# A change to a kernel

A Trainium2 kernel in raw Bass. Each change is traced through the code before it is run; then its result is given, and at the end why.

## The inputs

From the reference program:

~~~python
D_MODEL = 2048
BATCH = 1
SEQ = 256
DEPTH = 1
GRID_W = 64
CTX_LEN = 256
D_MIX = D_MODEL
D_ATTN = D_MIX // 2
D_RWKV = D_MIX - D_ATTN
HEAD_DIM = 64
N_HEADS_A = D_ATTN // HEAD_DIM
N_KV_HEADS = 4
GQA_GROUP = N_HEADS_A // N_KV_HEADS
WINDOW = 128
BLOCK = 128
BAND = BLOCK + 2 * WINDOW
ROPE_BASE = 10000.0
RWKV_HEAD = 64
N_HEADS_R = D_RWKV // RWKV_HEAD
D_DECAY_LORA = max(32, int(round(1.8 * D_RWKV ** 0.5 / 32)) * 32)
D_AAA_LORA = max(32, int(round(1.8 * D_RWKV ** 0.5 / 32)) * 32)
D_GATE_LORA = max(32, int(round(0.6 * D_RWKV ** 0.8 / 32)) * 32)
D_FF = -(-(8 * D_MODEL) // (3 * 256)) * 256
NORM_EPS = 1e-6
LNX_EPS = 64e-5
MASK_VALUE = -1e30
ATTN_SPLITS = (D_ATTN, N_KV_HEADS * HEAD_DIM, N_KV_HEADS * HEAD_DIM)
RWKV_SPLITS = (D_RWKV, D_RWKV, D_RWKV, D_DECAY_LORA, D_DECAY_LORA, D_AAA_LORA, D_AAA_LORA, D_GATE_LORA)
D_IN_ATTN = sum(ATTN_SPLITS)
D_IN_RWKV = sum(RWKV_SPLITS)
D_IN = D_IN_ATTN + D_IN_RWKV
F32 = jnp.float32
DEPTH_2 = 2
def setup_inputs(seed=0):
    out = dict(first_inputs(seed))
    for name, value in second_inputs(seed + 1).items():
        if name != "x":
            out[name + "_2"] = value
    return out
def setup_inputs(seed=0):
    import zlib
    import numpy as np
    out = dict(_drawn_inputs(seed))
    spreads = {}
    factors = {'attn_sink': 8.0,
     'k_a': 4.019,
     'lnx_g': 7.203,
     'lnx_b': 8.0,
     'norm_b_2': 8.0,
     'mem_norm_g_2': 8.0,
     'kv_norm_g_2': 8.0,
     'final_norm_g_2': 2.727}
    for name, (base, spread) in spreads.items():
        noise = np.random.default_rng([zlib.crc32(name.encode()), seed]).standard_normal(out[name].shape)
        drawn = base * np.exp(spread * noise) if base else spread * noise
        out[name] = jnp.asarray(drawn.astype(out[name].dtype))
    for name, factor in factors.items():
        out[name] = (out[name] * factor).astype(out[name].dtype)
    return out
~~~

## The kernel

This version passes the check below. Parts that the changes do not touch are left out, as marked.

~~~python
import itertools
from collections import Counter
from contextlib import ExitStack
import numpy as np
import concourse.bass as bass
from concourse import mybir
F32 = mybir.dt.float32
F32R = mybir.dt.float32r
ALU = mybir.AluOpType
ACT = mybir.ActivationFunctionType
AX = mybir.AxisListType
MUL, ADD, SUB, MAX = ALU.mult, ALU.add, ALU.subtract, ALU.max
# ... lines 13 to 18 left out
SEMAPHORES = (
# ... lines 20 to 31 left out
    + ["pre_mm", "pre_s", "pre_v", "pre_g", "inv_mm", "inv_v", "inv_s", "ld_inv", "zero_v", "xbd_s", "xbd_g", "adv_mm", "adv_s", "adv_v"]
# ... lines 33 to 55 left out
def weight_stream():
# ... lines 57 to 59 left out
    for i, w in enumerate((f"mem{lay}", n, kg) for lay in range(2) for n in range(8) for kg in range(4)):
# ... lines 61 to 73 left out
    for k0, k1 in ((0, 4), (4, 8), (8, 11)):
        if k0 == 0:
            in_turns("ffn1", 0, "ffn3", 0)
        for j in range(max(1, 2 * k0), 2 * k1):
            for i, w in enumerate((name, j, kg) for name in ("ffn1", "ffn3") for kg in range(4)):
# ... lines 79 to 101 left out
    for j, (name, nt, kg) in enumerate(names):
# ... lines 103 to 109 left out
EARLY_LOADS = {GATE + i: (at, free) for i, (at, free) in enumerate((
    (2, ("pre_mm", (7, "v"))), (3, ("pre_v", (7, "bh"))), (4, ("inv_mm", (7, 5, 1, "Xt"))), (5, ("inv_mm", (7, 5, 1, "T1"))),
    (0, ("adv_mm", (7, "U"))), (1, ("adv_mm", (5, "Z")))))}
EARLY_SPLITS = {GATE + i: free for i, free in enumerate((
# ... lines 114 to 171 left out
class Program:
    own_sem = None
    end_sem = None
    def __init__(self, mem, io, out, sems, table, e=None):
        self.A, self.io, self.out, self.sems, self.table = mem.__getitem__, io, out, sems, table
# ... lines 177 to 179 left out
        self.ps = self.A("ps")
        self.names()
    def sig(self, name, key, by=1):
        self.count[name] += by
        if self.live:
            assert self.table[name, key] == self.count[name], (name, key)
        else:
            assert (name, key) not in self.table, (name, key)
            self.table[name, key] = self.count[name]
        return self.sems[name]
# ... lines 190 to 196 left out
    def own(self):
# ... lines 198 to 212 left out
    def X(self, b):
        return self.ps[:, 4 + b, :]
    def G(self, b):
        return self.ps[:, b, :]
    def pair(self, b):
        return self.ps[:, b:b + 2, :].rearrange("p b n -> p (b n)")
# ... lines 219 to 221 left out
    def names(self):
        A = self.A
# ... lines 224 to 259 left out
        for n in ("lw", "t", "u", "Pinv"):
# ... lines 261 to 265 left out
        for p in range(2):
            q = {n: A(n + str(p)).rearrange("p (x c n) -> p x c n", x=2, c=8) for n in
                 ("ar", "AKA", "Xt", "X", "BT")}
# ... lines 269 to 288 left out
    def schedule(self):
# ... lines 290 to 308 left out
        both = [(fb, 0, "B", 128 * fb, "both", 0) for fb in range(2)]
# ... lines 310 to 337 left out
        for n, g in enumerate(outs):
# ... lines 339 to 342 left out
        for part, (k0, k1) in enumerate(((0, 4), (4, 8), (8, 11))):
# ... lines 344 to 376 left out
        before = None
# ... lines 378 to 433 left out
        at = T * (R % 2) if R >= 10 else 0
# ... lines 435 to 445 left out
    def gemm(self, name, nt, kgs, outs, frees, ev, w=256, kbase=0, norm=None):
# ... lines 447 to 451 left out
        for b, at in enumerate(job.banks):
# ... lines 453 to 455 left out
        for at, kg in enumerate(kgs):
# ... lines 457 to 473 left out
    def low(self, job):
        return self.ps[:, job.banks[0]:job.banks[0] + 2, T:2 * T]
    def high(self, job):
        return self.ps[:, job.banks[0]:job.banks[0] + 2, 0:T]
# ... lines 478 to 520 left out
    def tokens(self, n, first=0):
        f, b = (64 * (ck - first) for ck in self.chunks(n))
        return slice(f, f + 64), slice(b + 63, b - 1 if b else None, -1)
# ... lines 524 to 591 left out
    def inv_bank(self, s):
        return self.ps[:, 5 + 2 * s, :]
    def t_bank(self, s):
        return self.ps[:, 4 + 2 * s, 0:256]
    def x_bank(self, s):
        return self.ps[:, 4 + 2 * s, 256:512]
    def own_half(self, n, lv, s, d):
        X = self.A(f"X{n % 2}")[HALF[d], 512 * s:512 * s + 512].rearrange("p (c m) -> p c m", c=8)
        own = self.XD[HALF[d], s, :, 32 * d:32 * d + 32].rearrange("p c (b n) -> p c b n", n=2 ** lv)
        return own, self.even(X, lv)
# ... lines 602 to 664 left out
    def then_rotate(self, g):
        for i, _ in enumerate(g):
# ... lines 667 to 698 left out
        for tiles, after in groups:
# ... lines 700 to 723 left out
        before = None
        for tiles, after in groups:
# ... lines 726 to 802 left out
    def with_split(self, g, k):
        self.used_before = dict(self.used)
        for i, _ in enumerate(g):
# ... lines 806 to 812 left out
    def with_last_mix(self, name, heads):
        steps = 10 if name == "w_out_b" else 6
        for i, _ in enumerate(heads):
# ... lines 816 to 830 left out
SL = [slice(64 * c, 64 * c + 64) for c in range(8)]
HALF = (slice(0, 64), slice(64, 128))
class Tensor(Program):
# ... lines 834 to 891 left out
    def products(self, t, job, outs, w, kg, begun, final):
# ... lines 893 to 897 left out
        for kc in range(4):
            for n, (bi, off, kind, c0, acts, tb) in enumerate(outs):
# ... lines 900 to 912 left out
                if kind[0] == "W":
# ... lines 914 to 917 left out
                    else:
                        r = slice(128 * tb, 128 * tb + 128)
# ... lines 920 to 927 left out
                else:
                    o = self.G(job.banks[bi])[:, off:off + w]
                    r = slice(128 * tb, 128 * tb + 128)
                    pairs = [(o, ah[:, r], hi[:, kc, :]), (o, ah[:, r], lo[:, kc, :]), (o, al[:, r], hi[:, kc, :])]
                for m, (o, x, y) in enumerate(pairs):
# ... lines 933 to 951 left out
    def attn(self):
        def scores(j):
            c, qb = divmod(j, 2)
            for half, r in enumerate(HALF):
# ... lines 956 to 959 left out
            for half, r in enumerate(HALF):
# ... lines 961 to 969 left out
        def products(j):
# ... lines 971 to 976 left out
            for k in range(4):
                for half, r in enumerate(HALF):
# ... lines 979 to 1001 left out
        o = self.G(2)[:, 0:64].rearrange("p (b c h) -> p b c h", b=4, c=8)
        yield
        for c in range(8):
            self.wait_ge("kk_s", ("sq", c))
            for b in range(4):
                m = self.e.matmul(o[:, b, c, :], squares[:, c % 2, 128 * b:128 * b + 128], self.blk[:, ::64], start=True, stop=True)
            m.then_inc(self.sig("kk_mm", c), 1)
            yield
        yield from range(2)
    def key_scales(self):
        squares = self.A("sq")
        for c in range(8):
            self.bank(2 + c % 2, "kk_v", ("kk", c))
            self.wait_ge("kk_s", ("wide", c))
            for b in range(4):
                m = self.e.transpose(self.G(2 + c % 2)[:, 128 * b:128 * b + 128], squares[:, c % 4, 128 * b:128 * b + 128], self.ident)
            m.then_inc(self.sig("kk_mm", ("in", c)), 1)
            yield
    def bonus_a(self, c, k):
        aup = self.A("aup")
        self.bank(k, "out_s", (c, "th"))
        self.bank(k + 1, "out_s", (c, "th"))
        for d, h in enumerate(HALF):
            m = self.e.matmul(self.ps[:, k + d, 0:256], aup[h, 128 * c:128 * c + 128], self.wdad[h, 1, 256:512],
                              start=True, stop=True, skip_group_check=True)
        m.then_inc(self.sig("out_mm", (c, "a")), 1)
    def bonus_v(self, c, k):
        gup, gup2 = self.A("gup"), self.A("gup2")
        self.bank(k, "out_v", (c, "gated"))
        self.bank(k + 1, "out_v", (c, "bonus"))
        o = self.ps[:, k, 0:256]
        self.wait_ge("ld_gup", 1)
        self.wait_ge("ev_v", (("w_gd", 0, 0), ("g", 1)))
        self.e.matmul(o, gup[:, 128 * c:128 * c + 128], self.gd[:, 0, :], start=True, stop=False)
        self.e.matmul(o, gup2[96:128, 128 * c:128 * c + 128], self.gd[96:128, 1, :], start=False, stop=True).then_inc(self.sig("out_mm", (c, "gate")), 1)
        self.wait_ge("out_v", (c, "rk3"))
        self.e.matmul(self.ps[:, k + 1, 0:256], self.blk, self.rk[:, c % 4, :], start=True, stop=True).then_inc(self.sig("out_mm", (c, "rk")), 1)
    def two_banks(self, k, name, key):
        self.bank(k, name, key)
        self.bank(k + 1, name, key)
        return self.ps[:, k:k + 2, :].rearrange("p x (c n) -> p x c n", c=8)
    def pre_lw(self, n, k):
        wup, wd = self.A("wup"), self.A("lora")[:, 0, 64 * n:64 * n + 64]
        self.wait_ge("kk_s", "lora")
        self.wait_ge("ld_rwkv", 3)
        self.two_banks(k, "pre_v", (n, "lw1"))
        for j in range(2):
            for h in HALF:
                m = self.e.matmul(self.ps[h, k + j, :], wd[h, :], wup[h, 512 * j:512 * j + 512], start=True, stop=True)
        m.then_inc(self.sig("pre_mm", (n, "lw")), 1)
    def pre_ab(self, n, k):
        aup, ad = self.A("aup"), self.own_blocks(n // 4)[:, 128 * (n % 4):128 * (n % 4) + 128]
        self.two_banks(k, "pre_v", (n, "ab1"))
# ... lines 1055 to 1062 stand in the diff
        self.wait_ge("pre_s", (n, "lw"))
        self.by_blocks(k, self.A("lw"), self.rwc[:, 384:512], (n, "L"))
    def by_feature(self, o, lhs, rhs, name, key):
        for c in range(8):
            for s, r in enumerate(HALF):
                for d, h in enumerate(HALF):
                    m = self.e.matmul(o[h, s, c, :], lhs(r, s, d, c), rhs(r, s, d, c), start=True, stop=True)
        m.then_inc(self.sig(name, key), 1)
    def turned(self, k, src, key):
        for c in range(8):
            at = 128 * (c % 4)
            m = self.e.transpose(self.ps[:, k + c // 4, at:at + 128], src[:, 128 * c:128 * c + 128], self.ident)
        m.then_inc(self.sig("pre_mm", key), 1)
    def pre_v(self, n, k):
        for c in range(4):
            self.wait_ge("ev_v", (("w_v", c, 0), 1))
        self.wait_ge("pre_s", (n, "vb"))
        self.two_banks(k, "pre_s", (n, "vt"))
        self.turned(k, self.A("lw"), (n, "v"))
    def pre_k(self, n, k):
        self.two_banks(k, "pre_s", (n, "kt"))
        self.wait_ge("pre_v", (n, "kh"))
        self.turned(k, self.A("t"), (n, "k"))
    def pre_b(self, n, k):
        self.two_banks(k, "pre_s", (n, "btok"))
        self.wait_ge("pre_v", (n, "bh"))
        self.turned(k, self.A("u"), (n, "b"))
    def pre_bt(self, n, k):
        bh, ar = self.joint["u"], self.sets[n % 2]["ar"]
        o = self.two_banks(k, "pre_v", (n, "BT"))
        self.wait_ge("pre_v", (n, "ar1"))
# ... lines 1094 to 1101 stand in the diff
        self.by_feature(o, lambda r, s, d, c: kh[r, d, c, :], lambda r, s, d, c: ar[r, d, c, :], "pre_mm", (n, "ak"))
    def both_ar(self, n, r, d, c):
        a, b = sorted((AR_AT[n % 2] + 64 * (8 * d + c), ARR_AT + 512 * c + 128 * (n % 2) + 64 * d))
        return self.A("all")[r, a:2 * b - a].rearrange("p (x m) -> p x m", x=2)[:, :, 0:64]
    def two_products(self, n, half, k, lhs, key):
        o = self.ps[:, k:k + 2, :].rearrange("p s (c m) -> p s c m", c=4)
        for c in range(4 * half, 4 * half + 4):
            for s, r in enumerate(HALF):
                for d, h in enumerate(HALF):
                    m = self.e.matmul(o[h, s, c % 4, :], lhs[r, d, c, :], self.both_ar(n, r, d, c), start=True, stop=True)
        m.then_inc(self.sig("pre_mm", key), 1)
    def pre_bt2(self, n, half, k):
        self.two_banks(k, "pre_v", (n, f"bt2{half}"))
        self.wait_ge("pre_v", (n, "ar1"))
        self.wait_ge("pre_v", (n, "arr1"))
        self.two_products(n, half, k, self.joint["u"], (n, f"bt2{half}"))
    def pre_ak2(self, n, half, k):
        self.two_banks(k, "pre_v", (n, f"ak2{half}"))
        self.two_products(n, half, k, self.joint["t"], (n, f"ak2{half}"))
    def inv_t1(self, n, lv, s):
        q, o = self.sets[n % 2], self.t_bank(s).rearrange("p (a m) -> p a m", a=4)
        self.wait_ge("xbd_s", (n, lv, s))
        self.wait_ge("xbd_g", (n, lv, s))
        if lv == 1:
            self.wait_ge("pre_v", (n, "BT" if n < 4 else "bt21"))
        for c in range(8):
            m = self.e.matmul(o[HALF[c % 2], c // 2, :], q["BT"][:, s, c, :], self.XD[:, s, c, :], start=True, stop=True)
        m.then_inc(self.sig("inv_mm", (n, lv, s, "T1")), 1)
    def inv_x(self, n, lv, s):
        q, o = self.sets[n % 2], self.x_bank(s).rearrange("p (a m) -> p a m", a=4)
        self.wait_ge("inv_s", (n, lv - 1, s))
        self.wait_ge("inv_v", (n, lv, s, "T1"))
        for c in range(8):
            m = self.e.matmul(o[HALF[c % 2], c // 2, :], q["Xt"][:, s, c, :], self.T1[:, s, c, :], start=True, stop=True)
        m.then_inc(self.sig("inv_mm", (n, lv, s, "x")), 1)
    def inv_xt(self, n, lv, s):
        X, o = self.A(f"X{n % 2}")[:, 512 * s:512 * s + 512], self.inv_bank(s)
        if lv:
            self.wait_ge("inv_v", (n, lv, s, "x"))
        else:
            self.wait_ge("pre_v", (n, "X"))
            self.wait_ge("pre_s", (n, "X"))
            if n:
                self.wait_ge("inv_s", (n - 1, 5, s))
        for a in range(4):
            m = self.e.transpose(o[:, 128 * a:128 * a + 128], X[:, 128 * a:128 * a + 128], self.ident)
        m.then_inc(self.sig("inv_mm", (n, lv, s, "Xt")), 1)
    def adv_av(self, n, k):
        q = self.sets[n % 2]
        if n == 7:
            for s in range(2):
                self.wait_ge("inv_s", (7, 5, s))
        self.r_out = o = self.two_banks(k, "adv_s", (n, "R"))
        self.wait_ge("pre_v", (n, "AKA" if n < 4 else "ak21"))
        self.wait_ge("pre_s", (n, "vt"))
        for s in range(2):
            for c in range(8):
                for d, h in enumerate(HALF):
                    m = self.e.matmul(o[HALF[c % 2], d, 4 * s + c // 2, :], q["AKA"][h, s, c, :], q["vtok"][h, c, s, :],
# ... lines 1161 to 1163 left out
    def adv_r(self, n, k):
        q, Z, o = self.sets[n % 2], self.joint["Z"], self.r_out
        if n:
            self.wait_ge("adv_v", (n - 1, "z"))
            for crossed in range(2):
                for c in range(8):
                    for s, r in enumerate(HALF):
                        d = s ^ crossed
                        m = self.e.matmul(o[HALF[c % 2], d, 4 * s + c // 2, :], q["ar"][r, d, c, :], Z[r, d, c, :],
# ... lines 1173 to 1178 left out
    def adv_u(self, n, k):
        q, R = self.sets[n % 2], self.joint["R"]
        o = self.two_banks(k, "adv_s", (n, "U"))
# ... lines 1182 to 1184 left out
        for s in range(2):
            for a in range(4):
                for t, r in enumerate(HALF):
                    for d, h in enumerate(HALF):
                        m = self.e.matmul(o[h, t, 4 * s + a, :], q["Xt"][r, s, 2 * a + d, :], R[r, d, 4 * s + a, :], start=True, stop=True)
        m.then_inc(self.sig("adv_mm", (n, "U")), 1)
    def by_token(self, o, lhs, rhs, first, last):
        for c in range(8):
            for d, h in enumerate(HALF):
                for s, r in enumerate(HALF):
                    m = self.e.matmul(o[r, d, c, :], lhs(h, s, c), rhs(h, s, c), start=first and c == 0, stop=last, skip_group_check=True)
# ... lines 1196 to 1204 left out
    def adv_z(self, n, k):
        o = self.two_banks(k, "adv_v", (n, "z1" if n else "z"))
        self.wait_ge("pre_s", (n, "kt"))
        self.by_token(o, self.tokens_of(n, "ktok"), self.tokens_of(n, "vtok"), True, False)
        self.wait_ge("pre_s", (n, "btok"))
        self.wait_ge("adv_s", (n, "U"))
        self.by_token(o, self.tokens_of(n, "btok"), self.solved, False, True).then_inc(self.sig("adv_mm", (n, "Z")), 1)
    def adv_yz(self, n, k):
        q, Z = self.sets[n % 2], self.joint["Z"]
        self.y_out = o = self.two_banks(k, "adv_s" if n < 6 else "adv_v", (n, "y"))
        for c in range(8):
            for d in range(2):
                for r in HALF:
# ... lines 1218 to 1225 left out
    def out_mean(self, p):
# ... lines 1227 to 1238 left out
        for j in range(4):
            at = slice(128 * j, 128 * j + 128)
# ... lines 1241 to 1346 left out
    def dil_head(self, ms, c, h, last):
        at = lambda m: self.ring[m % len(self.ring)]
# ... lines 1349 to 1353 left out
        for qb in range(2):
# ... lines 1355 to 1357 left out
            b = self.pair(6) if qb else self.X(1 - ob)
# ... lines 1359 to 1381 left out
class Scalar(Program):
    own_sem, end_sem = "own_s", "end_s"
    def act(self, out, in_, func, **kw):
        return self.e.activation(out, in_, func, **kw)
    def begin(self):
        self.wait_ge("ld_const", 0)
        self.act(self.tm[0][:, 0:32], self.cst("c", 32), ACT.Tanh, scale=0.5).then_inc(self.sig("silu_s", 0), 1)
# ... lines 1389 to 1411 left out
        bank, group = (self.X(2), 3) if r < 3 else (self.X(0), 7)
# ... lines 1413 to 1416 left out
    def rooted(self, out, in_, scale, i):
        return self.act(out, in_, ACT.Sqrt, scale=scale, bias=self.cst("eps", 2)[:, i:i + 1])
# ... lines 1419 to 1434 left out
    def silu(self, again, half):
        at = slice(1024 * half, 1024 * half + 1024)
        self.wait_ge("ld_c2" if again else "ld_c", 0)
        self.act(self.silu_half[again][:, at], self.silu_in[:, at], ACT.Tanh, scale=0.5).then_inc(self.sig("silu_s", ("rows", again, half)), 1)
# ... lines 1439 to 1459 left out
    def ev_shift2(self, job, dst, c, f):
        self.wait_ge("mm", job.n)
        self.wait_ge("gain_v", "ts")
        for fb in range(2):
            self.act(dst[:, c + fb, :], self.G(job.banks[fb]), ACT.Copy,
                     scale=self.ts_rem[:, f + fb:f + fb + 1]).then_inc(self.sig("own_part", (job.key, fb)), 1)
    def rope_raw(self, R, bank, off, w, scale, key):
        if R >= 4:
            self.wait_ge("rope_v", (R - 4, "add"))
        self.act(self.tm[R % 4], self.G(bank)[:, off:off + w], ACT.Copy, scale=scale).then_inc(self.sig("ev_s", key), 1)
# ... lines 1470 to 1485 left out
    def ev_r(self, job, n):
        self.wait_ge("mm", job.n)
        self.wait_fence(self.hb_free)
        for fb in range(2):
            f = 2 * n + fb
            self.act(self.rT[:, f, :], self.G(job.banks[0])[:, 256 * fb:256 * fb + 256], ACT.Copy,
                     scale=self.ts_rem[:, f:f + 1]).then_inc(self.sig("own_part", (job.key, fb)), 1)
    def ev_gd(self, job):
        self.wait_ge("mm", job.n)
        self.wait_ge("ada_end", BY_PE[-1])
        for fb in range(2):
            self.act(self.gd[:, fb, :], self.G(job.banks[0])[:, 256 * fb:256 * fb + 256], ACT.Copy,
                     scale=self.ts_rem[:, 26 + fb:27 + fb]).then_inc(self.sig("own_part", (job.key, fb)), 1)
    def gd_gates(self):
        key = ("w_gd", 0, 0)
        for fb in range(2):
            self.wait_ge("ev_v", (key, fb - 1))
            self.act(self.gd[:, fb, :], self.gd[:, fb, :], ACT.Tanh, scale=0.5).then_inc(self.sig("own_part", (key, "t", fb)), 1)
    def attn(self):
        def context(j):
# ... lines 1506 to 1510 left out
            self.act(self.pbuf[j % 2][:, :, 256:512], self.ps[:, 4:6, 256:512], ACT.Copy).then_inc(self.sig("at_s", (j, "c")), 1)
        def soft(j):
            c, p, k = j // 2, self.pbuf[j % 2], 8 * (j % 8)
            self.wait_ge("at_v", (j, "nm"))
            for half in range(2):
                self.act(p[:, half, :], p[:, half, :], ACT.Exp, bias=self.cols[:, k + 2 + half:k + 3 + half],
# ... lines 1517 to 1519 left out
            self.act(es, es, ACT.Exp).then_inc(self.sig("at_s", (j, "es")), 1)
# ... lines 1521 to 1548 left out
    def rwkv_lora(self):
        self.wait_ge("ev_v", (("w_wa", 0, 0), 1))
        self.wait_ge("mod_v", LATE - 1)
        f, b = (self.wdad[h].rearrange("p l (o n) -> p l o n", o=2) for h in HALF)
        to_f, to_b = (self.A("lora")[h].rearrange("p l (o n) -> p l o n", o=2) for h in HALF)
# ... lines 1554 to 1558 left out
        for i in range(2):
            a, to = self.wdad[:, 1, 256 * i:256 * i + 256], self.own_blocks(i).rearrange("p (k x n) -> p x k n", k=4, x=2)
            for x in range(2):
                v = (a[:, ::-1] if x else a).rearrange("p (k n) -> p k n", k=4)
                self.act(to[:, x], v, ACT.Copy, scale=self.blk[:, 64 * x:64 * x + 1]).then_inc(
# ... lines 1564 to 1567 left out
    def key_norms(self):
        self.wait_fence(self.hb_free)
        for c in range(8):
            if c >= 2:
                self.wait_ge("kk_mm", c - 2)
            self.act(self.A("sq2")[:, c % 2, :], self.kT[:, c, :], ACT.Square, scale=self.cst("k_k", 8)[:, c:c + 1]).then_inc(self.sig("kk_s", ("sq", c)), 1)
            yield
        yield
        inverse = self.A("inv")
        flat = inverse.rearrange("p b c h -> p (b c h)")
        self.wait_ge("kk_v", "max")
        self.act(flat, flat, ACT.Sqrt).then_inc(self.sig("kk_s", "rt"), 1)
        yield
        for c in range(4):
            self.key_scale(c)
        yield
    def key_scales(self):
        for c in range(8):
            if 2 <= c < 6:
                self.wait_ge("kk_mm", ("in", c - 2))
                self.key_scale(c + 2)
            yield
    def key_scale(self, c):
        self.wait_ge("kk_v", "rc")
        self.act(self.A("sq")[:, c % 4, :].rearrange("p (b h n) -> p b h n", b=4, h=2),
                 self.A("inv")[:, :, c, :].unsqueeze(3).to_broadcast([128, 4, 2, 64]), ACT.Copy).then_inc(self.sig("kk_s", ("wide", c)), 1)
    def bonus_begin(self):
        self.wait_ge("pre_mm", self.last_pre(7))
        self.e.dma_start(self.A("gup"), self.io["g_up"][0:128, :]).then_inc(self.sig("ld_gup", 0, 16), 16)
        self.e.dma_start(self.A("gup2")[96:128, :], self.io["g_up"][128:160, :]).then_inc(self.sig("ld_gup", 1, 16), 16)
        self.wait_ge("pre_mm", (7, "ab"))
        self.wait_ge("pre_v", (7, "arr1"))
        self.wait_ge("inv_mm", (6, 5, 1, "T1"))
    def bonus_a(self, c, k):
        self.wait_ge("out_mm", (c, "a"))
        if c >= 2:
            self.wait_ge("out_v", (c - 2, "rk0"))
        for d in range(2):
            at = 32 + 8 * d + c
            self.act(self.th[:, c % 2, d, :], self.ps[:, k + d, 0:256], ACT.Tanh, bias=self.cols[:, at:at + 1],
                     scale=0.5).then_inc(self.sig("out_s", (c, "th" if d else "th0")), 1)
    def bonus_k(self, c):
        rk = self.rk[:, c % 4, :]
        self.wait_ge("out_v", (c, "rk0"))
        self.act(rk, rk, ACT.Identity, scale=self.cols[:, 16 + c:17 + c], bias=self.cols[:, 24 + c:25 + c]).then_inc(self.sig("out_s", (c, "rk1")), 1)
    def bonus_v(self, c, k):
        self.wait_ge("out_mm", (c, "gate"))
        self.act(self.A(f"gate{c // 4}")[:, c % 4, :], self.ps[:, k, 0:256], ACT.Copy, scale=self.cst("lnx_g", 8)[:, c:c + 1]).then_inc(self.sig("out_s", (c, "gate")), 1)
    def wait_done(self, n):
        if n < 2:
            self.wait_ge("at_mm", (15, "o"))
        else:
            self.wait_ge("adv_mm", self.last_adv(n - 2))
    def pre_lw(self, n, k):
        lw = self.A("lw")
        self.wait_ge("pre_v", (n, "lw1"))
        self.act(lw, lw, ACT.Tanh, scale=0.5).then_inc(self.sig("pre_s", (n, "lw0")), 1)
        self.wait_ge("pre_s", (n, "lw0"))
        self.act(lw, lw, ACT.Identity, scale=-0.5 * DECAY, bias=self.A("hk")[:, 16:17]).then_inc(self.sig("pre_s", (n, "lw")), 1)
    def pre_ab(self, n, k):
        t = self.A("t")
# ... lines 1629 to 1641 stand in the diff
        v = self.joint["lw"]
        self.act(v[:, 0], self.vT[:, :, 64 * n:64 * n + 64], ACT.Copy).then_inc(self.sig("pre_s", (n, "vf")), 1)
        self.act(v[:, 1], self.vT[:, :, self.tokens(n)[1]], ACT.Copy).then_inc(self.sig("pre_s", (n, "vb")), 1)
    def pre_v(self, n, k):
        self.wait_ge("pre_mm", (n, "v"))
        self.wait_done(n)
        self.act(self.A(f"vtok{n % 2}"), self.pair(k), ACT.Copy).then_inc(self.sig("pre_s", (n, "vt")), 1)
    def pre_k(self, n, k):
        self.wait_ge("pre_mm", (n, "k"))
        self.act(self.A(f"ktok{n % 2}"), self.pair(k), ACT.Copy).then_inc(self.sig("pre_s", (n, "kt")), 1)
    def pre_x(self, n, k):
        if n >= 2:
            self.wait_ge("inv_mm", (n - 2, 5, 1, "Xt"))
        elif n == 0:
            self.wait_ge("mm", TILES[GATE - 1].n)
        self.act(fc16(self.A(f"X{n % 2}"))[:, :, 1::2], self.rwc[:, 224:256].unsqueeze(1).to_broadcast([128, 16, 32]),
                 ACT.Copy).then_inc(self.sig("pre_s", (n, "X")), 1)
    def pre_b(self, n, k):
        self.wait_ge("pre_mm", (n, "b"))
        self.act(self.A(f"btok{n % 2}"), self.pair(k), ACT.Copy).then_inc(self.sig("pre_s", (n, "btok")), 1)
    def inv_xt(self, n, lv, s):
        Xt = self.A(f"Xt{n % 2}")[:, 512 * s:512 * s + 512]
        if lv < 5:
            if lv:
                self.wait_ge("inv_v", (n, lv, s, "x"))
            else:
                self.wait_ge("pre_v", (n, "X"))
                self.wait_ge("pre_s", (n, "X"))
                if n:
                    self.wait_ge("inv_mm", (n - 1, 5, s, "T1"))
                else:
                    self.wait_ge("zero_v", 1)
            self.act(*self.own_half(n, lv + 1, s, 1), ACT.Copy).then_inc(self.sig("xbd_s", (n, lv + 1, s)), 1)
        self.wait_ge("inv_mm", (n, lv, s, "Xt"))
        if lv == 0:
            self.wait_done(n)
        self.act(Xt, self.inv_bank(s), ACT.Copy).then_inc(self.sig("inv_s", (n, lv, s)), 1)
    def adv_r(self, n, k):
        self.wait_ge("adv_mm", (n, "R"))
        if n:
            self.wait_ge("adv_mm", (n - 1, "U"))
        self.act(self.A("R"), self.pair(k), ACT.Copy).then_inc(self.sig("adv_s", (n, "R")), 1)
    def adv_u(self, n, k):
        self.wait_ge("adv_mm", (n, "U"))
        if n:
            self.wait_ge("adv_mm", self.last_adv(n - 1))
        self.act(self.A("U"), self.pair(k), ACT.Copy).then_inc(self.sig("adv_s", (n, "U")), 1)
    def adv_y(self, n, k):
        if n < 6:
            self.wait_ge("adv_mm", (n, "Y"))
            for d, tx in enumerate(self.tokens(n, 4)):
                self.act(self.yT[:, :, tx], fc(self.ps[:, k + d, :]), ACT.Copy).then_inc(self.sig("adv_s", (n, "y" if d else "y0")), 1)
    def out_mean(self, p):
# ... lines 1695 to 1730 left out
    def ev_x(self, job, n, gate, r):
# ... lines 1732 to 1736 left out
        if r == 4:
# ... lines 1738 to 1740 left out
            for c in (2 * n, 2 * n + 1):
                self.act(self.acts["HA"][0][:, c, :], self.xt[:, c, :], ACT.Copy, scale=self.gs[:, 16 + c:17 + c]).then_inc(self.sig("n_hi", (4, c)), 1)
        self.act(self.work4[4 + n % 3][:, 0:2, :], self.xt[:, 2 * n:2 * n + 2, :], ACT.Square).then_inc(self.sig("sq_s", (r, n)), 1)
        if r == 4:
            for c in range(2):
                at = 2 * n + c
                self.act(self.work4[4 + n % 3][:, 2 + c, :], self.xt[:, at, :], ACT.Square,
                         scale=self.cst("final1", 16)[:, at:at + 1]).then_inc(self.sig("sq_s", (5, n) if c else (5, n, 0)), 1)
# ... lines 1749 to 1753 left out
    def glu_gate(self, job, j):
# ... lines 1755 to 1760 left out
        self.act(s[:, 0:2, :], s[:, 2:4, :], ACT.Tanh, scale=0.5).then_inc(self.sig("glu_s", (j, "th")), 1)
# ... lines 1762 to 1781 left out
        at = 8 * lay + n
# ... lines 1783 to 1785 left out
    def finish_on(self, kind, job, m):
        dst = self.ring[m % len(self.ring)]
        self.wait_ge("mm", job.n)
        if kind[:3] != "rot":
            self.ring_free(m)
            self.act(dst, self.low(job), ACT.Copy).then_inc(self.sig("ev_s", (job.key, "low")), 1)
            if kind == "gated":
                self.wait_ge("ev_v", (job.key, "r" if job.key[0] == "w_in_a" else 0))
                self.act(dst, self.gate_sum, ACT.Tanh, scale=0.5).then_inc(self.sig("ev_s", (job.key, "th")), 1)
        else:
            for c in range(2):
# ... lines 1797 to 1799 left out
                self.act(self.tm[R % 4], self.G(job.banks[c])[:, T:2 * T], ACT.Copy, scale=ROT_SCALE[kind]).then_inc(
                    self.sig("ev_s", (job.key, ("low", c))), 1)
    def mem_head(self, h, mk, mv, mq, mg, ch):
# ... lines 1803 to 1809 left out
        if h < 4:
            self.wait_ge("mh_s", "roots")
            for qb in range(2):
                at = slice(256 * qb, 256 * qb + 256)
                self.act(p[:, at], self.X(0)[:, at], ACT.Copy, scale=self.cols[:, 6 + qb:7 + qb]).then_inc(self.sig("mh_s", (h, "p") if qb else (h, "p", 0)), 1)
# ... lines 1815 to 1818 left out
        for qb in range(2):
            pq = p[:, 256 * qb:256 * qb + 256]
            self.act(pq, pq, ACT.Exp, bias=self.cols[:, k + 2 + qb:k + 3 + qb], scale=1.0 / 16,
# ... lines 1822 to 1850 left out
    def dil_head(self, ms, c, h, last):
        for qb in range(2):
            nk, u = qb + 1, 2 * h + qb
            w, k = 128 * nk, 4 * (u % 8)
            b = self.pair(6) if qb else self.X(1 - h % 2)
            p, pt = self.pb[u % 2][:, 0:3 * w], self.pt9[u % 2]
            self.wait_ge("dh_v", (u, "nm"))
            self.act(p, p, ACT.Exp, bias=self.cols[:, k + 1:k + 2], scale=128 ** -0.5,
# ... lines 1859 to 1870 left out
class Vector(Program):
    own_sem, end_sem = "own_v", "end_v"
    def tt(self, out, a, b, op):
        return self.e.tensor_tensor(out, a, b, op)
# ... lines 1875 to 1955 left out
    def silu(self, again, half):
        at = slice(1024 * half, 1024 * half + 1024)
# ... lines 1958 to 1969 left out
    def ada_columns(self, nt):
        r = self.row_sums(nt)
        dst = self.mod[:, 4 * nt:4 * nt + 4].rearrange("p (f t) -> p f t", t=2)[:, :, 0]
        self.tt(dst, r[:, 0], r[:, 1], ADD).then_inc(self.own(), 1)
# ... lines 1974 to 1989 left out
        for t, at in ((0, 0), (1, 16)):
# ... lines 1991 to 2038 left out
    def attn(self):
        negative = self.gs[:, 16:32]
        def scores(j):
# ... lines 2042 to 2047 left out
            self.tt(p[:, :, 0:256], self.ps[:, 4:6, 0:256], bc(self.amask[:, qb, :], 2, 256), ADD).then_inc(self.sig("at_v", (j, "mask")), 1)
# ... lines 2049 to 2079 left out
    def rwkv_begin(self):
        hk = self.A("hk")
        self.e.memset(self.PP[:, :, :, 0], 1.0).then_inc(self.own(), 1)
        self.e.memset(hk[:, 16:17], -0.5 * DECAY).then_inc(self.own(), 1)
        kac = self.cst("k_a", 8)
        for d in range(2):
            self.ts1(hk[:, 0:16].rearrange("p (c x) -> p x c", x=2)[:, d], kac, 0.5, None, MUL).then_inc(self.own(), 1)
    def bonus_constants(self):
        cols, kac = self.cols, self.cst("k_a", 8)
        self.gd_gates()
        for d in range(2):
            self.e.memset(self.XD[HALF[d], :, :, 32 - 32 * d:64 - 32 * d], 0.0).then_inc(self.sig("zero_v", d), 1)
        self.ts1(cols[:, 16:24], kac, 0.5, None, MUL).then_inc(self.own(), 1)
        self.ts1(cols[:, 24:32], kac, -1.0, 2.0, MUL, ADD).then_inc(self.own(), 1)
        self.ts1(cols[:, 32:48], self.cst("a0", 16), 0.5, None, MUL).then_inc(self.own(), 1)
    def key_norms(self):
        inverse = self.A("inv").rearrange("p b c h -> p (b c h)")
        for c in range(9):
            yield
        self.wait_ge("kk_mm", 7)
        self.ts1(inverse, self.G(2)[:, 0:64], 1e-12, None, MAX).then_inc(self.sig("kk_v", "max"), 1)
        self.wait_ge("kk_s", "rt")
        self.e.reciprocal(inverse, inverse).then_inc(self.sig("kk_v", "rc"), 1)
        yield
        yield
    def key_scales(self):
        for c in range(8):
            self.wait_ge("mm", TILES[GATE - 4 + c // 2].n)
            self.wait_ge("kk_mm", ("in", c))
            self.stt(self.A("kk")[:, c, :], self.kT[:, c, :], self.cst("k_k", 8)[:, c:c + 1], self.G(2 + c % 2), MUL, MUL).then_inc(
                self.sig("kk_v", ("kk", c)), 1)
            yield
    def x16(self, v):
        return v.rearrange("p x c n -> p (x c) n")
    def per_feature(self, v):
        return v.rearrange("p (x c) -> p c x", x=2).unsqueeze(3).to_broadcast([128, 8, 2, 64])
    def bank16(self, k):
        return self.pair(k).rearrange("p (c n) -> p c n", c=16)
    def mask(self, at, n):
        return self.rwc[:, at:at + 64].unsqueeze(1).to_broadcast([128, n, 64])
    def wait_done(self, n):
        if n >= 2:
            self.wait_ge("adv_mm", self.last_adv(n - 2))
    def pre_lw(self, n, k):
        if n == 0:
            self.wait_own()
            self.wait_ge("ld_rwkv", 3)
            self.wait_ge("mm", TILES[GATE - 6].n)
        self.wait_ge("pre_mm", (n, "lw"))
        if n:
            self.wait_ge("pre_mm", (n - 1, "v"))
        self.tt(self.A("lw"), self.pair(k), self.A("w0r"), ADD).then_inc(self.sig("pre_v", (n, "lw1")), 1)
    def pre_ab(self, n, k):
        self.wait_ge("pre_mm", (n, "ab"))
        if n:
# ... lines 2135 to 2141 stand in the diff
        self.wait_ge("pre_s", (n, "t"))
        if n == 0:
            self.wait_ge("kk_v", ("kk", 7))
            self.wait_ge("mm", TILES[GATE - 3].n)
        for d in range(2):
            self.stt(u[:, d], t[:, d], 1.0, kk[:, :, tk[d]], ADD, MUL).then_inc(self.sig("pre_v", (n, f"u{d}")), 1)
    def pre_kd(self, n):
        t, t16, tk = self.joint["t"], fc16(self.A("t")), self.tokens(n)
        self.wait_ge("pre_v", (n, "u1"))
        self.stt(t16, t16, -1.0, bcol(self.A("hk")[:, 0:16], 16, 64), ADD, MUL).then_inc(self.sig("pre_v", (n, "tb")), 1)
        self.wait_ge("pre_v", (n, "tb"))
        for d in range(2):
            self.stt(t[:, d], t[:, d], 1.0, self.kT[:, :, tk[d]], ADD, MUL).then_inc(self.sig("pre_v", (n, f"kd{d}")), 1)
    def pre_kh(self, n):
        t, u, Pinv = self.A("t"), self.A("u"), self.A("Pinv")
        self.wait_ge("pre_v", (n, "kd1"))
        self.wait_ge("pre_s", (n, "Pinv"))
        self.tt(t, t, Pinv, MUL).then_inc(self.sig("pre_v", (n, "kh")), 1)
        self.stt(u, u, -0.5, Pinv, MUL, MUL).then_inc(self.sig("pre_v", (n, "bh")), 1)
    def pre_v(self, n, k):
        ar, kk, tk = self.sets[n % 2]["ar"], self.A("kk"), self.tokens(n)
        self.wait_ge("pre_s", (n, "PP"))
        self.wait_done(n)
        for d in range(2):
            self.tt(ar[:, d], self.PP[:, d, :, 0:64], kk[:, :, tk[d]], MUL).then_inc(self.sig("pre_v", (n, f"ar{d}")), 1)
        if n >= 2:
            self.wait_ge("adv_v", (n - 2, "z"))
        self.e.tensor_copy(self.pcs[n % 2], self.x16(self.PP)[:, :, 64]).then_inc(self.sig("pre_v", (n, "pc")), 1)
    def pre_k(self, n, k):
        if n >= 4:
            tx = self.tokens(n, 4)
            for c in range(4):
                self.wait_ge("ev_v", (("w_r", c, 0), 0))
            for d in range(2):
                self.tt(self.sets[n % 2]["arr"][:, d], self.PP[:, d, :, 1:65], self.rT[:, :, tx[d]], MUL).then_inc(self.sig("pre_v", (n, f"arr{d}")), 1)
    def pre_bt(self, n, k):
        self.wait_ge("pre_mm", (n, "bt"))
        self.tt(fc16(self.A(f"BT{n % 2}")), self.bank16(k), self.mask(256, 16), MUL).then_inc(self.sig("pre_v", (n, "BT")), 1)
    def pre_x(self, n, k):
        X = fc16(self.A(f"X{n % 2}"))[:, :, ::2]
        self.wait_ge("pre_mm", (n, "x"))
        if n >= 2:
            self.wait_ge("inv_mm", (n - 2, 5, 1, "Xt"))
# ... lines 2185 to 2191 stand in the diff
        self.wait_ge("pre_mm", (n, "ak"))
        self.tt(fc16(self.A(f"AKA{n % 2}")), self.bank16(k), self.mask(256, 16), MUL).then_inc(self.sig("pre_v", (n, "AKA")), 1)
    def two_masked(self, n, half, k, own, rest, key):
        o = self.ps[:, k:k + 2, :].rearrange("p s (c x m) -> p x s c m", c=4, x=2)
        first = AR_AT[n % 2] > ARR_AT
        q, cs = self.sets[n % 2], slice(4 * half, 4 * half + 4)
        self.wait_ge("pre_mm", (n, f"{key}{half}"))
        for name, at, x in ((own, 256, first), (rest, 320, not first)):
            mask = self.rwc[:, at:at + 64].unsqueeze(1).unsqueeze(1).to_broadcast([128, 2, 4, 64])
            last = self.tt(q[name][:, :, cs, :], o[:, int(x)], mask, MUL)
            last.then_inc(self.sig("pre_v", (n, f"{key}{half}" if name == rest else f"{key}{half}a")), 1)
    def pre_bt2(self, n, half, k):
        self.two_masked(n, half, k, "BT", "BTr", "bt2")
    def pre_ak2(self, n, half, k):
        self.two_masked(n, half, k, "AKA", "AKAr", "ak2")
    def inv_t1(self, n, lv, s):
        if n == 0 and lv == 1:
            self.wait_ge("ld_inv", 0)
        mask = self.A("rwm")[:, 64 * lv - 64:64 * lv].rearrange("p (t n) -> p t n", t=2).unsqueeze(1).to_broadcast([128, 8, 2, 32])
        both = self.t_bank(s).rearrange("p (c n) -> p c n", c=8).unsqueeze(2).to_broadcast([128, 8, 2, 32])
        self.wait_ge("inv_mm", (n, lv, s, "T1"))
        self.tt(self.T1[:, s].rearrange("p c (t n) -> p c t n", t=2), both, mask, MUL).then_inc(self.sig("inv_v", (n, lv, s, "T1")), 1)
    def inv_x(self, n, lv, s):
        X = self.A(f"X{n % 2}")[:, 512 * s:512 * s + 512].rearrange("p (b e n) -> p b e n", e=2, n=2 ** lv)[:, :, 0, :]
        self.wait_ge("inv_mm", (n, lv, s, "x"))
        self.tt(X, X, self.x_bank(s).rearrange("p (b n) -> p b n", n=2 ** lv), ADD).then_inc(self.sig("inv_v", (n, lv, s, "x")), 1)
    def adv_y(self, n, k):
        if n >= 6:
            self.wait_ge("adv_mm", (n, "Y"))
            self.wait_ge("adv_s", (5, "y"))
            for d, tx in enumerate(self.tokens(n, 4)):
                y = self.yT[:, :, tx]
                self.tt(y, y, fc(self.ps[:, k + d, :]), ADD).then_inc(self.sig("adv_v", (n, "y" if d else "y0")), 1)
    def adv_z(self, n, k):
        Z, z16, pc = self.A("Z"), fc16(self.A("Z")), bcol(self.pcs[n % 2], 16, 64)
        self.wait_ge("adv_mm", (n, "Z"))
        if n == 0:
            self.wait_ge("pre_v", (n, "pc"))
            self.tt(z16, self.bank16(k), pc, MUL).then_inc(self.sig("adv_v", (n, "z")), 1)
        else:
            self.tt(Z, Z, self.pair(k), ADD).then_inc(self.sig("adv_v", (n, "z1")), 1)
            self.wait_ge("adv_v", (n, "z1"))
            self.tt(z16, z16, pc, MUL).then_inc(self.sig("adv_v", (n, "z")), 1)
    def bonus_begin(self):
        self.wait_ge("inv_mm", (6, 5, 1, "Xt"))
    def bonus_a(self, c, k):
        rk = self.rk[:, c % 4, :]
        self.wait_ge("out_s", (c, "th"))
        if c >= 4:
            self.wait_ge("out_mm", (c - 4, "rk"))
        self.tt(rk, self.th[:, c % 2, 0, :], self.th[:, c % 2, 1, :], ADD).then_inc(self.sig("out_v", (c, "rk0")), 1)
    def bonus_k(self, c):
        rk, rkc = self.rk[:, c % 4, :], self.cst("r_k", 8)[:, c:c + 1]
# ... lines 2245 to 2248 left out
    def bonus_v(self, c, k):
        self.wait_ge("out_mm", (c, "rk"))
        b = self.rT[:, c, :]
        self.tt(b, self.ps[:, k + 1, 0:256], self.vT[:, c, 256:512], MUL).then_inc(self.sig("out_v", (c, "bonus")), 1)
        self.wait_ge("out_v", (c, "bonus"))
        self.wait_ge("out_s", (c, "gate"))
        self.stt(b, b, self.cst("lnx_b", 8)[:, c:c + 1], self.ps[:, k, 0:256], ADD, MUL).then_inc(self.sig("out_v", (c, "gated")), 1)
# ... lines 2256 to 2322 left out
    def root_of_sums(self, r):
        self.inverse_root(r)
        if r == 4:
            first, second = self.rst
            self.wait_ge("rms_v", 4)
            self.tt(second, self.X(0)[:, T:2 * T], first, MUL).then_inc(self.sig("rms_v", "once"), 1)
            self.wait_ge("rms_v", "once")
            self.tt(second, second, first, MUL).then_inc(self.sig("rms_v", "scaled"), 1)
# ... lines 2331 to 2333 left out
            self.tt(second, second, first, MUL).then_inc(self.sig("rms_v", 5), 1)
# ... lines 2335 to 2393 left out
    def softmax_rows(self, name, of, acts, p, k, scale):
# ... lines 2395 to 2397 left out
        self.ts1(nm, mx, -scale, None, MUL).then_inc(self.sig(name, (*of, "nm")), 1)
# ... lines 2399 to 2425 left out
    def ret_head(self, h, mq, mk, mv, mg, c, last):
# ... lines 2427 to 2435 left out
        for kb in range(2):
            at = slice(256 * kb, 256 * kb + 256)
# ... lines 2438 to 2447 left out
    def dil_head(self, ms, c, h, last):
        ob, g = h % 2, self.ring[ms[9] % len(self.ring)]
        for qb in range(2):
            nk, u = qb + 1, 2 * h + qb
            w = 128 * nk
            b = self.pair(6) if qb else self.X(1 - ob)
# ... lines 2454 to 2469 left out
class Gpsimd(Program):
    own_sem, end_sem = "own_g", "end_g"
    def inv_xt(self, n, lv, s):
        if lv < 5:
            if lv:
                self.wait_ge("inv_v", (n, lv, s, "x"))
            else:
                self.wait_ge("pre_v", (n, "X"))
                self.wait_ge("pre_s", (n, "X"))
# ... lines 2479 to 2483 left out
    def tt(self, out, a, b, op):
        return self.e.tensor_tensor(out, a, b, op)
# ... lines 2486 to 2544 left out
class Sync(Program):
    def rwkv_load(self):
# ... lines 2547 to 2553 left out
        for i, (dst, name) in enumerate((("wup", "w_up"), ("w0r", "w0"))):
            self.e.dma_start(self.A(dst), self.io[name]).then_inc(self.sig("ld_rwkv", i + 2, 16), 16)
    def schedule(self):
        A, io = self.A, self.io
# ... lines 2558 to 2605 left out
AR_AT = (128 * 256, 32 * 256)
ARR_AT = 104 * 256
# ... lines 2608 to 2615 left out
def memory(nc, base):
    m = {}
    def at(name, off, shape, dt=F32):
# ... lines 2619 to 2629 left out
    for i, n in enumerate(("hbh", "hbl", "hah", "hal")):
# ... lines 2631 to 2658 left out
    for i, n in enumerate(("Xt1", "btok1", "lw", "Pinv", "X1", "BT1", "ktok1", "AKA1", None, "vtok1", "wup", "w0r", "U", "Z")):
        if n:
            at(n, 4 * i * K, [1024])
    for i, n in enumerate(("t", "u", None, "X0")):
        if n:
            at(n, hal + 4 * i * K, [1024])
    for i, n in enumerate(("vtok0", "btok0")):
        at(n, hbh + 8 * K + 4 * i * K, [1024])
    for i, n in enumerate(("BT0", "Xt0", "ktok0", "AKA0")):
        at(n, hbl + 4 * i * K, [1024])
    for i, o in enumerate(AR_AT):
        m[f"ar{i}"] = m["all"][:, o:o + 1024]
# ... lines 2671 to 2689 left out
def bass_program(nc, io, out):
    with ExitStack() as ctx:
# ... lines 2692 to 2694 left out
        mem["ps"] = ctx.enter_context(nc.psum_tensor("ps", [128, 8, 512], F32))[:]
# ... lines 2696 to 2704 left out
def tables():
# ... lines 2706 to 2750 left out
    own = p[:, None, None] // 64 == np.arange(2)[None, :, None]
    c["rwkv_m"] = np.concatenate([(block[lv][:, even[lv]][:, None, :] & own).reshape(128, 64) for lv in range(1, 6)], 1).astype(f)
# ... lines 2753 to 2807 left out
~~~

## The check

Each version is built for the chip and then run in the instruction-level simulator with its race detector on. The run must end, and the outputs must be finite and agree with the reference within bounds. A version can fail by a data race, a semaphore race, a deadlock, NaN or inf, wrong values, a read of memory that it has not written, or a refusal by the build. The simulator fills memory that was never written with NaN and refuses most reads of bytes that still belong to an earlier tile.

## Change 1, to the kernel above

~~~diff
--- before.py
+++ after.py
@@ -1055,8 +1055,10 @@
         self.by_blocks(k, aup, ad, (n, "ab"))
     def by_blocks(self, k, lhs, rhs, key):
         for c in range(8):
-            at = 128 * (c % 4)
-            m = self.e.matmul(self.ps[:, k + c // 4, at:at + 128], lhs[:, 128 * c:128 * c + 128], rhs, start=True, stop=True)
+            for s, r in enumerate(HALF):
+                for d, h in enumerate(HALF):
+                    own, feats = slice(64 * d, 64 * d + 64), slice(128 * c + 64 * s, 128 * c + 64 * s + 64)
+                    m = self.e.matmul(self.ps[r, k + d, 64 * c:64 * c + 64], lhs[h, feats], rhs[h, own], start=True, stop=True)
         m.then_inc(self.sig("pre_mm", key), 1)
     def pre_decay(self, n, k):
         self.two_banks(k, "pre_s", (n, "PP"))
@@ -1094,8 +1096,9 @@
         self.by_feature(o, lambda r, s, d, c: bh[r, d, c, :], lambda r, s, d, c: ar[r, d, c, :], "pre_mm", (n, "bt"))
     def pre_x(self, n, k):
         bh, ar = self.joint["u"], self.sets[n % 2]["ar"]
-        o = self.two_banks(k, "pre_v", (n, "X1"))
-        self.by_feature(o, lambda r, s, d, c: ar[r, d, c, :], lambda r, s, d, c: bh[r, d, c, :], "pre_mm", (n, "x"))
+        self.two_banks(k, "pre_v", (n, "X1"))
+        o = self.ps[:, k:k + 2, 0:256].rearrange("p s (c m) -> p s c m", c=8)
+        self.by_feature(o, lambda r, s, d, c: ar[r, d, c, :], lambda r, s, d, c: bh[r, d, c, ::2], "pre_mm", (n, "x"))
     def pre_ak(self, n, k):
         kh, ar = self.joint["t"], self.sets[n % 2]["ar"]
         o = self.two_banks(k, "pre_v", (n, "AKA"))
@@ -1629,13 +1632,13 @@
         self.wait_ge("pre_v", (n, "ab1"))
         self.act(t, t, ACT.Tanh, scale=0.5).then_inc(self.sig("pre_s", (n, "t")), 1)
     def pre_decay(self, n, k):
-        L = self.ps[:, k:k + 2, :].rearrange("p b (c x n) -> p (b c) x n", c=4, x=2)
+        L = self.ps[:, k:k + 2, :].rearrange("p x (c n) -> p c x n", c=8)
         self.wait_ge("pre_mm", (n, "L"))
         if n:
             self.wait_ge("pre_v", (n - 1, "bh"))
         else:
             self.wait_ge("mm", TILES[GATE - 5].n)
-        self.act(self.A("Pinv"), self.pair(k), ACT.Exp, scale=-1.0).then_inc(self.sig("pre_s", (n, "Pinv")), 1)
+        self.act(self.A("Pinv").rearrange("p (c x n) -> p c x n", c=8, x=2), L, ACT.Exp, scale=-1.0).then_inc(self.sig("pre_s", (n, "Pinv")), 1)
         if n:
             self.wait_ge("pre_v", (n - 1, "arr1" if n > 4 else "pc"))
         self.act(self.PP.rearrange("p x c n -> p c x n")[:, :, :, 1:65], L, ACT.Exp).then_inc(self.sig("pre_s", (n, "PP")), 1)
@@ -2135,7 +2138,7 @@
             self.wait_ge("pre_mm", self.last_pre(n - 1))
         else:
             self.wait_ge("mm", TILES[GATE - 4].n)
-        self.tt(self.A("t").rearrange("p (c x n) -> p c x n", c=8, x=2), self.pair(k).rearrange("p (c x n) -> p c x n", c=8, x=2),
+        self.tt(self.A("t").rearrange("p (c x n) -> p c x n", c=8, x=2), self.ps[:, k:k + 2, :].rearrange("p x (c n) -> p c x n", c=8),
                 self.per_feature(self.cst("a0", 16)), ADD).then_inc(self.sig("pre_v", (n, "ab1")), 1)
     def pre_decay(self, n, k):
         t, u, kk, tk = self.joint["t"], self.joint["u"], self.A("kk"), self.tokens(n)
@@ -2185,7 +2188,8 @@
         elif n == 0:
             self.wait_ge("mm", TILES[GATE - 1].n)
         first, unit = (self.rwc[:, at:at + 32].unsqueeze(1).to_broadcast([128, 16, 32]) for at in (160, 192))
-        self.tt(X, self.bank16(k)[:, :, ::2], first, MUL).then_inc(self.sig("pre_v", (n, "X1")), 1)
+        X4, o = X.rearrange("p (s c) m -> p s c m", s=2), self.ps[:, k:k + 2, 0:256].rearrange("p s (c m) -> p s c m", c=8)
+        self.tt(X4, o, first.rearrange("p (s c) m -> p s c m", s=2), MUL).then_inc(self.sig("pre_v", (n, "X1")), 1)
         self.wait_ge("pre_v", (n, "X1"))
         self.tt(X, X, unit, ADD).then_inc(self.sig("pre_v", (n, "X")), 1)
     def pre_ak(self, n, k):
~~~

### Trace

1. Hunks in order.
 - Tensor `by_blocks`: 8 matmuls of K=128, N=128 become 32 of K=64, M=64, N=64. The target moves from bank `k + c // 4`, column 128(c%4), to bank `k + d`, column 64c. It serves keys `(n,"ab")` and `(n,"L")`.
 - Tensor `pre_x`: moving operand `bh[..., ::2]` and output view `ps[:, k:k+2, 0:256]` with 32 columns per c.
 - Scalar `pre_decay`: new view `L`, and `Pinv` written through a 4-axis view.
 - Vector `pre_ab`: new PSUM view for input 0.
 - Vector `pre_x`: input 0 from the packed 256 columns, with X and the mask split into (s c).
 No semaphore, key or wait changes.

2. `by_blocks` arithmetic: is the old sum over 128 rows equal to the new sum over 64? Old: out[f, 64d+j] = sum over both halves of `lhs[p, f] * rhs[p, 64d+j]`. The new one keeps only half d. It is equal if `rhs` is zero off its diagonal blocks. For "ab", the operand comes from `own_blocks`, filled by `self.act(to[:, x], v, ACT.Copy, scale=self.blk[:, 64 * x:64 * x + 1])`. `blk` serves as the per-head sum over 64 rows (`self.e.matmul(..., self.blk, self.rk...)`), so column 64x is nonzero only in half x. The dropped terms are zeros, and the kept block is still scaled. For "ab" this closes.

3. For "L", `rhs` is `self.rwc[:, 384:512]`, whose table rows are left out. What do the rows mean? `pre_lw` writes `self.ps[h, k + j, :]` from `wd[h]` and `wup[h]`, Vector adds `w0r` to that into `lw`, and Scalar then works on `lw` in place, so `lw` rows are 64 tokens of one direction per half. The old `L` was read as (c, x, n) with x the direction and then exponentiated into `PP[:, x, c, 1:65]`. A running decay that mixed forward and backward tokens would have no use here, since `PP[:, d]` multiplies direction d's `kk` tokens. The printed use therefore requires a block-diagonal matrix. The table itself is unseen, which leaves a small doubt.

4. Indices by hand.
 - c=0, s=0, d=0: features 0..63, rows 0..63, target partitions 0..63, bank k, columns 0..63.
 - c=3, s=1, d=0: features 448..511, rows 0..63, partitions 64..127, bank k, columns 192..255.
 - c=7, s=1, d=1: features 960..1023, rows 64..127, `own` 64..127, partitions 64..127, bank k+1, columns 448..511.
 Feature 128c+64s+i lands on partition 64s+i, as the old 128-column load placed it. All 512 columns of both banks and all partitions are written once.

5. Do two row tiles write one bank at once? The Trainium skill's PSUM page states that TensorE writes from different row tiles of one tiling mode into one bank and quadrant collide if nothing orders them. Row half is `HALF[d]` and bank is `k + d`, so bank k receives only rows 0..63 and bank k+1 only rows 64..127. Within a bank the two s values are different column tiles on disjoint partitions, which that page allows. The previous user of the banks is covered by `two_banks`, called in `pre_ab` and `pre_decay` before `by_blocks`, with a release key posted by an evacuating engine. No collision.

6. Written bits: each matmul has `start=True, stop=True`, so it clears the bits of its bank over its quadrants and overwrites its columns. A later c clears the bits of earlier columns but not their data, and nothing accumulates onto them. `by_feature` issues the same kind of single-matmul groups. Closed.

7. Signal: only the last matmul carries `then_inc(self.sig("pre_mm", key), 1)`. Does that cover the other row tile? The TensorE page of the Trainium skill says matmuls complete in program order even across tiles, and that one increment on the last is sound. The count per key stays 1.

8. Readers of "ab": Vector `pre_ab` reads `self.ps[:, k:k + 2, :].rearrange("p x (c n) -> p c x n", c=8)`, so element (c, x, n) is at bank k+x, column 64c+n, where step 4 put it. The output view of `t` is "(c x n)", and `per_feature` is [128, 8, 2, 64]. All three shapes agree, each has at most three free axes, which fits the three 3-D patterns of a tensor_tensor, and only one tensor is from PSUM. Later users read `t` in SBUF, whose layout is unchanged.

9. Readers of "L": Scalar's `L` is "p x (c n) -> p c x n", shape [128, 8, 2, 64]. The `Pinv` view "p (c x n) -> p c x n" puts (c,x,n) at 128c+64x+n. The old flat `pair(k)` copy put bank c//4, column 128(c%4)+64x+n, at the same 128c+64x+n. `Pinv` keeps its layout for `pre_kh`. `PP.rearrange("p x c n -> p c x n")[:, :, :, 1:65]` has the same shape as `L`. A read stepping between banks stays in dim 0's partitions with a later step of 512 elements, inside the PSUM tensor. The banks are released by `(n,"PP")`, posted after both reads in one queue. Closed.

10. Tensor `pre_x`: `o` is [128, 2, 8, 32]. For `o[h, s, c, :]`, s=0, c=0 is bank k, columns 0..31, and s=1, c=7 is bank k+1, columns 224..255. The right operand `bh[r, d, c, ::2]` has 32 elements, columns 0,2,..,62, so both sides have N=32. A stepped fp32 moving operand already occurs as `self.blk[:, ::64]`. Row tile r goes with bank s as before, so there is no new collision. The even columns of a product depend only on the even columns of the right operand, so the values are the old even columns.

11. Vector `pre_x`: the old read was `bank16(k)[:, :, ::2]`, index 8s+c. The new `o` is (s, c, 32) over the packed columns. `X4` splits axis 16 as (s c), s=2, giving the same index 8s+c; its steps are 512, 64 and 2 elements within `X`, assuming `fc16` is the 16-way split that its uses show. The mask is a broadcast of 16 with step 0; splitting it gives steps 0 and 0 with counts 2 and 8, no merge of unlike steps. Shapes are [128,2,8,32] on all three, three free axes each. Whether the rearrange accepts a split of a broadcast axis is not printed; a split requires no contiguity, so no refusal is indicated.

12. Are unwritten PSUM columns read? Columns 256..511 of the two banks are no longer written by `pre_x`. The only printed reader under key "X1" takes `0:256`. `pre_bt` and `pre_ak` keep the full `by_feature` output from `two_banks` and read `bank16(k)` under their own keys. The odd X columns come from Scalar's constant copy of `rwc[:, 224:256]`, untouched. The second Vector op `self.tt(X, X, unit, ADD)` still waits on `(n,"X1")`, so the in-place order holds.

13. Weighing: every writer whose layout moved has its printed reader moved to match, and no wait is lost. The riskiest new access is the pair of 64-row tiles in `by_blocks`, closed by the target `self.ps[r, k + d, ...]` with `lhs[h, feats]`, one row tile per bank. The remaining doubts are the unseen table of `rwc` and the split of a broadcast view. The forecast is a pass.

Verdict before the run: it passes the check (chance of passing: 90 in 100).

### Result

The version passed the check.

## Why change 1 passed

A near version failed with a data race:

~~~text
PsumBankConflict: PSUM bank conflict (core 0): PE WRITE(ps) and the earlier PE WRITE(ps) both use PSUM bank 0, partitions 0-31, and nothing orders them: the earlier instruction is PE instruction #3710 and engine PE is only synchronized with PE instructions through #3693. PSUM collision: two Tensor Engine matmuls from different row tiles (stationary operands at SBUF partitions 0 and 64, tiling mode 64x64) write the same PSUM bank quadrant (partitions 0-63 and 0-63) without ordering. The PE array runs different row tiles of one tiling mode concurrently; on trn2 this is NRT error 1004 (PSUM_COLLISION) at 4 or more fp32 columns per matmul and silently wrong sums at 1-2 columns.
[cut]
~~~

From that version to this one:

~~~diff
--- before.py
+++ after.py
@@ -1056,9 +1056,8 @@
     def by_blocks(self, k, lhs, rhs, key):
         for c in range(8):
-            at = 128 * (c % 4)
             for s, r in enumerate(HALF):
                 for d, h in enumerate(HALF):
                     own, feats = slice(64 * d, 64 * d + 64), slice(128 * c + 64 * s, 128 * c + 64 * s + 64)
-                    m = self.e.matmul(self.ps[r, k + c // 4, at:at + 128][:, own], lhs[h, feats], rhs[h, own], start=True, stop=True)
+                    m = self.e.matmul(self.ps[r, k + d, 64 * c:64 * c + 64], lhs[h, feats], rhs[h, own], start=True, stop=True)
         m.then_inc(self.sig("pre_mm", key), 1)
     def pre_decay(self, n, k):
@@ -1099,5 +1098,5 @@
         bh, ar = self.joint["u"], self.sets[n % 2]["ar"]
         self.two_banks(k, "pre_v", (n, "X1"))
-        o = self.ps[:, k, :].rearrange("p (s c m) -> p s c m", s=2, c=8)
+        o = self.ps[:, k:k + 2, 0:256].rearrange("p s (c m) -> p s c m", c=8)
         self.by_feature(o, lambda r, s, d, c: ar[r, d, c, :], lambda r, s, d, c: bh[r, d, c, ::2], "pre_mm", (n, "x"))
     def pre_ak(self, n, k):
@@ -1634,5 +1633,5 @@
         self.act(t, t, ACT.Tanh, scale=0.5).then_inc(self.sig("pre_s", (n, "t")), 1)
     def pre_decay(self, n, k):
-        L = self.ps[:, k:k + 2, :].rearrange("p b (c x n) -> p (b c) x n", c=4, x=2)
+        L = self.ps[:, k:k + 2, :].rearrange("p x (c n) -> p c x n", c=8)
         self.wait_ge("pre_mm", (n, "L"))
         if n:
@@ -1640,5 +1639,5 @@
         else:
             self.wait_ge("mm", TILES[GATE - 5].n)
-        self.act(self.A("Pinv"), self.pair(k), ACT.Exp, scale=-1.0).then_inc(self.sig("pre_s", (n, "Pinv")), 1)
+        self.act(self.A("Pinv").rearrange("p (c x n) -> p c x n", c=8, x=2), L, ACT.Exp, scale=-1.0).then_inc(self.sig("pre_s", (n, "Pinv")), 1)
         if n:
             self.wait_ge("pre_v", (n - 1, "arr1" if n > 4 else "pc"))
@@ -2140,5 +2139,5 @@
         else:
             self.wait_ge("mm", TILES[GATE - 4].n)
-        self.tt(self.A("t").rearrange("p (c x n) -> p c x n", c=8, x=2), self.pair(k).rearrange("p (c x n) -> p c x n", c=8, x=2),
+        self.tt(self.A("t").rearrange("p (c x n) -> p c x n", c=8, x=2), self.ps[:, k:k + 2, :].rearrange("p x (c n) -> p c x n", c=8),
                 self.per_feature(self.cst("a0", 16)), ADD).then_inc(self.sig("pre_v", (n, "ab1")), 1)
     def pre_decay(self, n, k):
@@ -2190,5 +2189,6 @@
             self.wait_ge("mm", TILES[GATE - 1].n)
         first, unit = (self.rwc[:, at:at + 32].unsqueeze(1).to_broadcast([128, 16, 32]) for at in (160, 192))
-        self.tt(X, self.ps[:, k, :].rearrange("p (b m) -> p b m", b=16), first, MUL).then_inc(self.sig("pre_v", (n, "X1")), 1)
+        X4, o = X.rearrange("p (s c) m -> p s c m", s=2), self.ps[:, k:k + 2, 0:256].rearrange("p s (c m) -> p s c m", c=8)
+        self.tt(X4, o, first.rearrange("p (s c) m -> p s c m", s=2), MUL).then_inc(self.sig("pre_v", (n, "X1")), 1)
         self.wait_ge("pre_v", (n, "X1"))
         self.tt(X, X, unit, ADD).then_inc(self.sig("pre_v", (n, "X")), 1)
~~~

The riskiest place is `by_blocks`. It used to issue matmuls over all 128 rows; now each matmul takes `lhs[h, feats]` from one 64-row half, so consecutive matmuls with d=0 and d=1 sit in different row tiles. Nothing orders them on the PE, and both write partitions `r`. The target `self.ps[r, k + d, 64 * c:64 * c + 64]` keeps them apart: rows 0–63 write only bank k, rows 64–127 only bank k+1.

The near version wrote `self.ps[r, k + c // 4, at:at + 128][:, own]`, so d=0 and d=1 shared a bank and partitions, in disjoint columns. That is the pattern of the message: stationary operands at partitions 0 and 64, tiling mode 64x64, one bank quadrant. It also packed `pre_x` into one bank with `self.ps[:, k, :]`, where `by_feature` puts row half s in that same bank. The message does not name which pair it met; bank 0 fits either, and `by_blocks` is the likely one since the L and ab products come earlier in the code. Here `pre_x` again gives each s its own bank through `k:k + 2, 0:256`.

The rule, that different row tiles of one tiling mode may not write one bank quadrant together, stands in the message and on the PSUM page. The moved readers follow the new layout.

The trace in hindsight. The forecast was right. Step 5 decided it for `by_blocks`, and step 10 for `pre_x`: row half and bank move together in both. Steps 4, 8 and 9 recount correctly: element (c, x, n) is at bank k+x, column 64c+n, and lands at 128c+64x+n in `Pinv`. Step 3 rested on the unprinted table behind `self.rwc[:, 384:512]`, step 2 on the inferred block form of `blk`, and step 11 on `fc16` and on splitting a broadcast axis. The pass settles that the build accepts that split and that the dropped off-diagonal terms do not matter within the check's bounds. Step 7's order of completion on the chip is a skill page's claim, which this run does not test.

To carry over. When a full-row matmul is split into 64-row halves, list bank and partitions of each half's output: different row tiles of one tiling mode that nothing orders need different banks (or quadrants), even where their columns are disjoint. Then move every reader to the new layout.
